# A change to a kernel

A Trainium2 kernel in Tile. Each change is traced through the code before it is run; then its result is given, and at the end why.

## The inputs

From the reference program:

~~~python
D_MODEL = 1024
BATCH = 1
SEQ = 256
DEPTH = 2
CTX_LEN = 256
GRID_W = 64
N_MIXERS = 2
D_FF = 4 * D_MODEL
S5_GROUP_CH = 16
S5_GROUPS = D_MODEL // S5_GROUP_CH
S5_STATE = 64
S5_DT_MIN = 1e-3
S5_DT_MAX = 1e-1
GDN_KEY_HEADS = 8
GDN_VALUE_HEADS = 16
GDN_HEAD_DIM = 128
GDN_QK_DIM = GDN_KEY_HEADS * GDN_HEAD_DIM
GDN_V_DIM = GDN_VALUE_HEADS * GDN_HEAD_DIM
GDN_CHUNK = 64
GDN_CONV = 5
GDN_IN_DIM = 2 * GDN_QK_DIM + 2 * GDN_V_DIM + 4 * GDN_VALUE_HEADS
N_S5_LAYERS = (DEPTH + 1) // 2
N_GDN_LAYERS = DEPTH // 2
NORM_EPS = 1e-6
kernel_name = 'hybrid_s5_gated_deltanet_dit'
~~~

The reference program's inputs, by name, type and shape:

~~~text
x: float32 [1, 256, 1024]
c: float32 [1, 1024]
ctx: float32 [1, 256, 1024]
c_ctx: float32 [1024]
ada_w: float32 [2, 1024, 6144]
ada_b: float32 [2, 6144]
norm1_w: float32 [2, 1024]
norm2_w: float32 [2, 1024]
mlp_w1: float32 [2, 1024, 4096]
mlp_w2: float32 [2, 4096, 1024]
s5_lam_re: float32 [1, 2, 64, 64]
s5_lam_im: float32 [1, 2, 64, 64]
s5_log_dt: float32 [1, 2, 64]
s5_b_re: float32 [1, 2, 64, 64, 16]
s5_b_im: float32 [1, 2, 64, 64, 16]
s5_c_re: float32 [1, 2, 64, 16, 64]
s5_c_im: float32 [1, 2, 64, 16, 64]
s5_d: float32 [1, 1024]
s5_w_glu: float32 [1, 1024, 2048]
gdn_w_in: float32 [1, 1024, 6208]
gdn_conv_w: float32 [1, 5, 4096]
gdn_a_log: float32 [1, 2, 16]
gdn_dt_bias: float32 [1, 2, 16]
gdn_onorm_w: float32 [1, 128]
gdn_w_out: float32 [1, 2048, 1024]
final_norm_w: float32 [1024]
~~~

## The kernel

This version passes the check below. Parts that the changes do not touch are left out, as marked.

~~~python
from contextlib import ExitStack
import numpy as np
import concourse.bass as bass
import concourse.tile as tile
from concourse import mybir
from concourse._compat import with_exitstack
F32 = mybir.dt.float32
F32R = mybir.dt.float32r
F16 = mybir.dt.float16
BF16 = mybir.dt.bfloat16
AF = mybir.ActivationFunctionType
OP = mybir.AluOpType
class Clock:
# ... lines 14 to 31 left out
    def region(self, ap):
        lo = ap.offset
        if len(ap.ap):
            row = ap.ap[0][0]
            lo = lo % row if row > 0 and str(ap.space) != "MemoryType.DRAM" else 0
        hi = a = lo
# ... lines 38 to 54 left out
    def ready(self, ap):
        t = self.access(ap)
        lo, hi = self.region(ap)
        for a, b, e, *_ in self.wr.get(ap.tensor.name, ()):
            if a <= hi and lo <= b:
                t = max(t, e)
        return t
    def later(self, ap, eng):
        t = 0.0
        lo, hi = self.region(ap) if eng != "tensor" else (0, 1 << 30)
        for L in (self.wr, self.rd):
            for x in L.get(ap.tensor.name, ()):
                if x[0] <= hi and lo <= x[1]:
# ... lines 68 to 89 left out
    def done(self, ap, t, write, eng=None, start=0.0):
# ... lines 91 to 93 left out
        if write:
            lo, hi = self.region(ap)
            self.note(self.wr.setdefault(ap.tensor.name, []), lo, hi, t, eng, start)
        elif self.fill:
            self.note(self.rd.setdefault(ap.tensor.name, []), *self.region(ap), t, eng, start)
    def note(self, w, lo, hi, t, eng, start):
        if self.fill:
            for x in w:
                if lo <= x[0] and x[1] <= hi and x[3] == eng:
                    t, start = max(t, x[2]), max(start, x[4])
        w[:] = [x for x in w if x[0] < lo or x[1] > hi or self.fill and x[3] != eng][-24:] + [(lo, hi, t, eng, start)]
# ... lines 105 to 116 left out
    def shift(self, d):
# ... lines 118 to 120 left out
        for x in (self.wr, self.rd):
            for n in x:
                x[n] = [(lo, hi, t + d, eng, start + d) for lo, hi, t, eng, start in x[n]]
# ... lines 124 to 137 left out
    def issue(self, eng, op, args, kw):
# ... lines 139 to 155 left out
        else:
# ... lines 157 to 181 left out
            else:
                psum = any(bass.MemoryType.PSUM in str(x.space) for x in ins)
                extra = sum(hasattr(kw.get(k), "ap") for k in ("scale", "bias"))
# ... lines 185 to 264 left out
        self.gen, self.prio, self.after, self.eng = gen, prio, [a for a in after if a], eng
# ... lines 266 to 269 left out
    while live and not (until and all(t.end is not None for t in until)):
# ... lines 271 to 321 left out
def host_layout(i):
# ... lines 323 to 333 left out
    def rows(v):
        return v.reshape(2, 8, 2, 4, 64).transpose(2, 4, 0, 1, 3).reshape(128, 64)
    lam = [rows(a[n][0]) for n in ("s5_lam_re", "s5_lam_im")]
    lam.append(rows(np.broadcast_to(a["s5_log_dt"][0][:, :, None], (2, 64, 64))))
# ... lines 338 to 377 left out
class K:
    def __init__(self, ctx, tc, ins, outs):
        self.tc, self.nc, self.I, self.O = tc, Timed(tc), ins, outs
# ... lines 381 to 383 left out
        self.row = self.pool(ctx, "row", 2)
# ... lines 385 to 391 left out
    def pool(self, ctx, name, bufs, **kw):
        return ctx.enter_context(self.tc.tile_pool(name=name, bufs=bufs, **kw))
    def bank(self, name, tag="bank", **kw):
# ... lines 395 to 397 left out
    def rpow(self, ss, n, scale):
        nc = self.nc
        m = self.row.tile([128, n], F32, name="ms")
        nc.vector.tensor_scalar(m, ss, scale, EPS, op0=OP.mult, op1=OP.add)
# ... lines 402 to 404 left out
    def ada_init(self, pool):
# ... lines 406 to 409 left out
        nc.scalar.activation(th, cc, AF.Tanh, scale=0.5)
# ... lines 411 to 430 left out
    def ada(self, l, b, pool):
# ... lines 432 to 452 left out
        row = pool.tile([128, 512], F32, name="arow", tag="adab", bufs=1)
        nc.scalar.copy(row, acc)
# ... lines 455 to 462 left out
        for v in range(2):
            dst = self.mcol[l][:, 2 * b + v].rearrange("p s (j q) -> p j q s", j=2)
            nc.scalar.copy(dst, src[:, v, :, :, :, 0])
        yield
    def ada_steps(self, l, b, pool):
        ld, mm = self.ada_load(l, b), self.ada(l, b, pool)
        for kt in range(8):
# ... lines 470 to 472 left out
            next(mm)
            next(mm)
            yield
        for _ in mm:
            yield
    def s5_powers(self, lam):
        nc = self.nc
        W = 64
# ... lines 481 to 499 left out
        def exp_parts(x):
            th = t()
            nc.scalar.activation(th, x, AF.Tanh, scale=1.0 / 16)
# ... lines 503 to 529 left out
        sn, cs, sh = t(), t(), t()
        nc.scalar.activation(sn, ang, AF.Sin)
        nc.scalar.activation(cs, carg, AF.Sin)
        nc.scalar.activation(sh, ang, AF.Sin, scale=0.5)
# ... lines 534 to 543 left out
        tt(mag, cs, OP.mult, ar)
# ... lines 545 to 556 left out
        mr = tt(em, cs, OP.mult)
# ... lines 558 to 619 left out
    def s5_w(self, b):
# ... lines 621 to 625 left out
        for d in range(2):
            yield from self.Wslots.take()
            tmp = self.bank("wtmp", "scan", bufs=1).rearrange("p (g t c) -> p g t c", g=8, t=4)
            W = self.W[b, d] = E.tile([128, 8, 8, 16], F32, name="W", bufs=NW)
            self.mul_bc(nc.vector, W, tmp, eb[:, :, :, d], bc[:, :, d], d == 0)
            nc.scalar.copy(W0[:, d, 0:8], W[:, :, 7 if d == 0 else 0])
# ... lines 632 to 634 left out
    def s5_in(self, b):
        nc = self.nc
        for d in range(2):
            Sin = []
            for q in range(2):
# ... lines 640 to 644 left out
                nc.scalar.copy(s.rearrange("p a b -> p (a b)"), tp)
# ... lines 646 to 661 left out
            if d == 0:
                nc.scalar.copy(C[:, :, :, 1:32], xv[:, :, :, 0:31])
                nc.scalar.copy(L, xv[:, :, :, 31:63])
            else:
                nc.scalar.copy(C[:, :, :, 0:31], xv[:, :, :, 1:32])
                nc.scalar.copy(L[:, :, :, 0:31], xv[:, :, :, 33:64])
                nc.scalar.copy(L[:, :, :, 31:32], xv[:, :, :, 0:1])
# ... lines 669 to 674 left out
    def s5_v(self, b, Vv, eng, late):
# ... lines 676 to 685 left out
        nc.scalar.activation(C0, bc[:, 0], AF.Identity, scale=self.nsg)
# ... lines 687 to 695 left out
    def s5_k(self, p, late):
# ... lines 697 to 700 left out
        for e in range(2):
# ... lines 702 to 715 left out
            nc.scalar.copy(strip[:, e], sp[:, 0:480])
# ... lines 717 to 728 left out
        for e in range(2):
# ... lines 730 to 737 left out
            nc.scalar.copy(self.yT[:, b], yp)
# ... lines 739 to 741 left out
    def s5_xn(self):
# ... lines 743 to 756 left out
        for s in range(2):
            for t in range(2):
                nc.scalar.activation(xn[:, :, s, t], xt[:, s, t].rearrange("p (g c) -> p g c", c=16), AF.Identity,
                                     scale=r[:, 2 * s + t:2 * s + t + 1])
# ... lines 761 to 767 left out
    def s5_u(self, pool):
# ... lines 769 to 781 left out
        nc.scalar.copy(md.rearrange("p a g s -> p a s g"), mp[:, 0:256].rearrange("p (a s g) -> p a s g", a=2, s=2))
# ... lines 783 to 790 left out
    def s5_scan(self, lo, hi):
        V = self.nc.vector
        for n in range(lo, hi):
            def at(n, swap=False):
                v = self.X[n // 32][:, :, :, 0]
                rs, ds, cs = v.ap[1][0], v.ap[2][0], 32
                n = n % 32
                return bass.AP(tensor=v.tensor, offset=v.offset + cs * n + (rs if swap else 0),
                               ap=[list(v.ap[0]), [-rs if swap else rs, 2], [ds + cs * (31 - 2 * n), 2], [1, 32]])
# ... lines 800 to 806 left out
    def s5_out(self, b, s):
        nc = self.nc
        Hs = self.late.tile([128, 2, 2, 4, 32], F32, name="Hs", bufs=NHS)
        for ri in range(2):
            for g2 in range(2):
                src = self.X[s][g2 * 64:g2 * 64 + 64, ri, :, :, 4 * b:4 * b + 4].rearrange("p d c g -> p d g c")
                (nc.vector.tensor_copy if (s and g2) else nc.scalar.copy)(Hs[ri * 64:ri * 64 + 64, :, g2], src)
# ... lines 814 to 873 left out
class K2(K):
    def wsplit(self, src, shape, eng, pin=False):
# ... lines 876 to 879 left out
        lo = self.wr.tile([128, 1024], F32R, name="wlo", tag="wlo", bufs=self.nlo)
        ops = [nc.scalar.copy(hi, raw), eng.tensor_tensor(lo, raw, hi.bitcast(F32), op=OP.subtract)]
# ... lines 882 to 885 left out
        return v(hi), v(lo)
# ... lines 887 to 891 left out
    def gate_bcast(self, l, vec, streams, scale, gates, name, tag=None, pool=None, row=None, late=False):
        nc = self.nc
        b, h = divmod(vec, 2)
        row = row if row is not None else (pool or gates).tile([128, 512], F32, name=name + "r", **(dict(tag="Hs" if pool is self.late else "hf", bufs=2) if pool else {}))
        nc.sync.dma_start(row, self.arow[l, b])
        out = {}
        for s in streams:
            sel = (C_SELX, C_SELC)[s]
            g = out[s] = gates.tile([128, 1024], F32, name=f"{name}{s}", **(dict(tag=name) if pool else {}))
            for jj in range(2):
# ... lines 902 to 905 left out
                if late:
                    self.pin(i)
                    self.pin(nc.scalar.mul(o, ps, scale))
                else:
                    nc.vector.tensor_scalar(o, ps, scale, None, op0=OP.mult)
# ... lines 911 to 917 left out
    def split_out(self, h, hi, lo, eng):
        self.nc.scalar.copy(hi, h)
        eng.tensor_tensor(lo, h, hi.bitcast(F32), op=OP.subtract)
# ... lines 921 to 932 left out
    def norm_cols(self, pool, tp, x, dg, mod, s, out, t, half, eng, acts=(1, 3)):
# ... lines 934 to 941 left out
        for q in range(4):
            a, b = [m[:, s, 4 * half + q:4 * half + q + 1] for m in mod]
            if q in acts:
                nc.scalar.activation(hf[:, q], tp[:, q * 128:q * 128 + 128], AF.Identity, scale=a, bias=b)
# ... lines 946 to 956 left out
    def w_split(self, blocks):
        nc = self.nc
        for _, shape, *dst in blocks:
# ... lines 960 to 965 left out
            hi, lo = dst or [self.wr.tile([128, 1024], F32R, name=n, tag=n, bufs=self.nhi) for n in ("whi", "wlo")]
            nc.scalar.copy(hi, raw)
            n = 4 if self.loeng[0] is self.loeng[1] is nc.gpsimd else 2
            for j in range(n):
                h = slice(j * 1024 // n, (j + 1) * 1024 // n)
                self.loeng[2 * j // n].tensor_tensor(lo[:, h], raw[:, h], hi[:, h].bitcast(F32), op=OP.subtract)
            self.wslot.give()
            (self.wout if dst else self.wq).append([t.rearrange("p (a b) -> p a b", a=shape[0]) for t in (hi, lo)])
# ... lines 974 to 979 left out
    def y_split(self, s, b):
# ... lines 981 to 984 left out
        nc.scalar.copy(nat(self.yh), src)
# ... lines 986 to 988 left out
    def glu(self, s, pool):
# ... lines 990 to 992 left out
        for cg in range(4):
# ... lines 994 to 1007 left out
            for i in range(2):
                th = self.gl.tile([128, 256], F32, name="gth", bufs=2)
                nc.scalar.activation(th, ps[i][:, 256:512], AF.Tanh, scale=0.5)
                m = self.gl.tile([128, 256], F32, name="gm", bufs=2)
                nc.vector.scalar_tensor_tensor(m, th, 1.0, ps[i][:, 0:256], op0=OP.add, op1=OP.mult)
                cs = slice(cg * 256, cg * 256 + 256)
                x = self.xr[2 * s + i][:, cs]
                nc.gpsimd.tensor_tensor(m, m, g1[:, cs], op=OP.mult)
                nc.vector.tensor_tensor(x, x, m, op=OP.add)
    def mlp(self, pool, hh, hl, xr, gate, order, done):
# ... lines 1018 to 1021 left out
        def second(g, h1):
            h1h, h1l = h1
            ws = self.stream.get(4)
            for t in order:
                for dh in range(2):
                    ps = self.bank("w2")
                    for ft in range(4):
                        wh, wl = ws[ft]
                        sl = slice(t * 128, t * 128 + 128)
                        cs = slice(dh * 512, dh * 512 + 512)
                        self.mm3(ps, h1h[:, ft, sl], h1l[:, ft, sl], wh[:, 0, cs], wl[:, 0, cs], ft == 0, ft == 3, nt == 2 and g == 7)
                    a = pool.tile([128, 512], F32, name="ma", bufs=2)
                    nc.vector.tensor_tensor(a, ps, gate[t][:, cs], op=OP.mult)
                    (nc.gpsimd if g < 7 else nc.vector).tensor_tensor(xr[t][:, cs], xr[t][:, cs], a, op=OP.add)
# ... lines 1036 to 1078 left out
    def final(self, pool, xl, t):
# ... lines 1080 to 1089 left out
        for h in range(2):
            c = slice(512 * h, 512 * h + 512)
            if h == 0:
                nc.scalar.activation(y[:, c], z[:, c], AF.Identity, scale=r)
# ... lines 1094 to 1096 left out
def s5_phase(ctx, k):
    nc = k.nc
    with ExitStack() as cs:
        ck, ce = ExitStack(), ExitStack()
        k.ps = cs.enter_context(k.tc.tile_pool(name="ps5", bufs=4, space=bass.MemoryType.PSUM))
        k.mid = mid = k.pool(ck, "mid", 1, side="right")
        k.long = k.pool(cs, "long", 1)
# ... lines 1104 to 1110 left out
        def ecs(b):
# ... lines 1112 to 1120 left out
            nc.scalar.copy(k.ec[b].rearrange("p a b c d -> p (a b c d)"), p)
# ... lines 1122 to 1159 left out
        more = [(0, 1), (0, 2)]
# ... lines 1161 to 1171 left out
        for b, after in ((0, []), (1, []), (2, []), (3, [0]), (4, [1]), (7, [2])):
# ... lines 1173 to 1185 left out
        k.late = k.pool(cs, "late", 1, reuse_waits="tile")
# ... lines 1187 to 1194 left out
            V[b] = T(vgen(b), 1, [V[4], Ec[b]], "gpsimd")
        for p in range(NV // 2, 4):
            Kk[p] = T(k.s5_k(p, mid), 2, [V[2 * p + 1]], "tensor")
        for b in range(8):
            outs.append(T(k.s5_out(b, 0), 1, [Kk[b // 2], scan[0]] + outs[-1:], "tensor"))
        rest = drive(k.clock, rest + scan + [V[b] for b in range(NV, 8)] + [Kk[p] for p in range(NV // 2, 4)] + outs,
                     until=outs + scan + [a1, a2, lds])
        ck.close()
        k.clock.behind["vector"] = k.laststep.name
        res = k.pool(ctx, "res", 1, side="right", reuse_waits="tile")
        xr = [res.tile([128, 1024], F32, name=f"xr{t}") for t in range(4)]
        for t in range(4):
            nc.sync.dma_start(xr[t], k.I["ctx" if t < 2 else "x"][t % 2 * 128:t % 2 * 128 + 128])
        cg = ctx.enter_context(ExitStack())
        k.glu_init(k.pool(cg, "glu", 1, side="right", reuse_waits="tile"), xr)
        blocks = [(k.I["w_glu"][cg, t], (2, 512)) for s in range(2) for cg in range(4) for t in range(4)]
        ld, sp = T(k.w_load(blocks), 0, [], "sync"), T(k.w_split(blocks), 0, [], "scalar")
        ys = [[], []]
        for b in range(8):
            ys[0].append(T(k.y_split(0, b), 0, [], "scalar"))
        for b in range(8):
            outs.append(T(k.s5_out(b, 1), 1, [Kk[b // 2], scan[1]] + outs[-1:], "tensor"))
            ys[1].append(T(k.y_split(1, b), 0, [outs[-1]], "scalar"))
        glu = T(k.glu(0, k.late), 4, [], "tensor")
        rest = drive(k.clock, rest + outs + ys[0] + ys[1] + [glu, ld, sp], until=ys[1] + [glu])
    return xr, cg, rest
NEG = -1e30
M_INC, M_U, M_A, M_ID, M_OFF, M_G, NCONST2 = 0, 128, 256, 896, 960, 1024, 1026
NPR, NT, NQK, NCH, NHI, NRB, LZ = 1, 2, 4, 3, 2, 3, 2
NEARLY = 10
MS = (0, 1, 1, 0, 2, 3, 3, 2)
GDN0 = 803.4465179647354
def host_consts2():
    c = np.zeros((128, NCONST2), np.float32)
    p = np.arange(128) % 64
    J, I = p[:, None], np.arange(64)[None, :]
    for d in range(2):
        c[:, M_INC + 64 * d:M_INC + 64 * d + 64] = np.where((I >= J, I <= J)[d], 0.0, NEG)
        a, b = (J, I) if d == 0 else (I, J)
        c[:, M_U + 64 * d:M_U + 64 * d + 64] = (I == J) | ((a % 2 == 0) & (b == a + 1))
        i, j = (J, I) if d == 0 else (I, J)
        for n, s in enumerate((2, 4, 8, 16, 32)):
            m = (i // (2 * s) == j // (2 * s)) & (i % (2 * s) >= s) & (j % (2 * s) < s)
            o = M_A + 64 * (5 * d + n)
            c[:, o:o + 64] = m | (I == J)
    c[:, M_ID:M_ID + 64] = I == J
    c[:, M_OFF:M_OFF + 64] = -1.0 * (I != J)
    r = np.arange(128)
    c[:, M_G] = np.where(r % 32 >= 16, 0.0, np.where(r < 64, -1.0, 1.0))
    c[:, M_G + 1] = (r % 32 < 16) & (r >= 64)
    return c
def host_layout2(i):
    out = host_weights(i)
    out["consts2"] = np.ascontiguousarray(host_consts2(), dtype=np.float32)
    return out
class K3(K2):
    def gdn_init(self, pool):
        nc, V, G = self.nc, self.nc.vector, self.nc.gpsimd
        P = self.g = pool
        c2 = self.c2 = P.tile([128, NCONST2], F32, name="c2")
        nc.sync.dma_start(c2, self.I["consts2"])
        self.cw = P.tile([128, 32, 5], F32, name="cw")
        nc.sync.dma_start(self.cw, self.I["conv"])
        self.onh = P.tile([128, 1], F32, name="on")
        nc.sync.dma_start(self.onh, self.I["onorm"])
        self.pp, self.npp = [], 0
        for n in range(2):
            t = P.tile([128, 524], F32, name=f"pp{n}")
            self.pin(G.memset(t, 0.0))
            self.pp.append(t)
        self.id16 = P.tile([128, 64], F16, name="id16")
        self.pin(G.tensor_copy(self.id16, c2[:, M_ID:M_ID + 64]))
        self.idm2 = P.tile([128, 128], F16, name="idm2")
        self.pin(G.tensor_scalar(self.idm2, self.ident, -2.0, None, op0=OP.mult))
        self.id1k = P.tile([128, 64], F32, name="id1k")
        self.pin(G.tensor_scalar(self.id1k, c2[:, M_ID:M_ID + 64], 1024.0, None, op0=OP.mult))
        V.tensor_scalar(self.cw, self.cw, 0.5, None, op0=OP.mult)
        V.tensor_scalar(self.onh, self.onh, 0.5, None, op0=OP.mult)
        self.nb, self.lo = [], []
        for n in range(2):
            for L, name in ((self.nb, "nb"), (self.lo, "lo")):
                L.append(P.tile([128, 8, 128], F16, name=f"{name}{n}"))
        self.cb = [self.bank(f"c{n}", f"c{n}", bufs=1) for n in range(3)]
        self.cp = [(b[:, 0:128], b[:, 128:256], b[:, 256:384]) for b in self.cb] + [tuple(b[:, 384:512] for b in self.cb)]
        self.nhi, self.loeng = NHI, (G, V)
        self.wslot, self.hslot, self.wq = Slots(4), Slots(NHI), []
        self.cslot, self.fslot = Slots(2), Slots(2)
        self.pslots, self.nproj = [Slots(NPR), Slots(1)], 0
# ... lines 1283 to 1289 stand in the diff
        return bass.AP(tensor=v.tensor, offset=v.offset, ap=[list(v.ap[0]), [2 * ms, 2], [-ms, 2], [1, n]])
    def gdn_gates(self, tmp, o):
        nc, V, G = self.nc, self.nc.vector, self.nc.gpsimd
        P, c2 = self.g, self.c2
        gc = tmp.tile([128, 2], F32, name="gc")
        nc.sync.dma_start(gc, self.I["gcol"])
        ps, slot = o.pop("ps"), o.pop("slot")
        room = iter(("ub0", "ub1", "ub0", "ub1", "ub0", "ub1", "N", "N"))
        def t():
            tag = next(room)
            return (self.gb.tile([128, 512], F32, name="gt", tag=tag) if tag == "N" else
                    self.gw.tile([128, 512], F32, name="gt", tag=tag, bufs=NRB))
        gs, gm = c2[:, M_G:M_G + 1], c2[:, M_G + 1:M_G + 2]
        s, a, e = t(), t(), t()
        V.tensor_scalar(s, ps, gs, gc[:, 0:1], op0=OP.mult, op1=OP.add)
        slot.give()
        V.scalar_tensor_tensor(a, s, -1.0, s, op0=OP.mult, op1=OP.max)
        nc.scalar.activation(e, a, AF.Exp, scale=-1.0)
        yield
        z, z2 = t(), t()
        q, r = a, t()
        V.tensor_scalar(z, e, 2.0, None, op0=OP.add)
        V.reciprocal(z, z)
        V.tensor_tensor(z, z, e, op=OP.mult)
        V.tensor_tensor(z2, z, z, op=OP.mult)
        yield
        V.tensor_scalar(r, z2, 2.0 / 15, None, op0=OP.mult)
        for k in (13, 11, 9, 7, 5, 3):
            V.scalar_tensor_tensor(r, r, 2.0 / k, z2, op0=OP.add, op1=OP.mult)
        yield
        V.scalar_tensor_tensor(q, r, 2.0, z, op0=OP.add, op1=OP.mult)
        V.scalar_tensor_tensor(q, s, 0.0, q, op0=OP.max, op1=OP.add)
        ea = tmp.tile([128, 1], F32, name="ea")
        self.pin(nc.scalar.activation(ea, gc[:, 1:2], AF.Exp))
        co = tmp.tile([128, 1], F32, name="co")
        V.tensor_scalar(ea, ea, 1.0, None, op0=OP.add)
        V.tensor_tensor(ea, ea, gm, op=OP.mult)
        V.tensor_tensor(co, gs, ea, op=OP.subtract)
        lg = e
        V.tensor_scalar(lg, q, co, None, op0=OP.mult)
        GR = z2
        V.tensor_copy(GR[0:64], lg[0:64])
        m = z
        for d in range(2):
            r = slice(64 + 32 * d, 96 + 32 * d)
            G.memset(m[r], 1.0)
            G.memset(m[r, (0 if d == 0 else 63):512:64], 0.0)
            f = lambda x: x[r] if d == 0 else bass.AP(tensor=x.tensor, offset=x[r].offset + 511, ap=[list(x[r].ap[0]), [-1, 512]])
            V.tensor_tensor_scan(f(GR), f(m), f(lg), 0.0, op0=OP.mult, op1=OP.add)
        self.grd = self.dram.tile([2, 16, 512], F32, name="grd")
        for d in range(2):
            for h2 in range(2):
                r = 64 + 32 * d + h2
                dst = bass.AP(tensor=self.grd.tensor, offset=self.grd.offset + 8192 * d + 64 * h2, ap=[[1024, 8], [128, 8], [1, 64]])
                nc.sync.dma_start(dst, GR[r:r + 16:2].rearrange("p (c i) -> p c i", i=64))
        yield
        tp = self.tr("gtp")
        for b in range(4):
            nc.tensor.transpose(tp[:, b * 128:b * 128 + 128], GR[:, b * 128:b * 128 + 128], self.ident)
        lp = self.tr("glp")
        for k in range(8):
            for d in range(2):
                c = k if d == 0 else (3 - k if k < 4 else 11 - k)
                last = c * 64 + (63 if d == 0 else 0)
                o = k * 32 + d * 16
                nc.tensor.matmul(lp[:, o:o + 16], GR[64:128, last:last + 1].to_broadcast([64, 128]),
                                 self.ident[64:128, 64 + 32 * d:64 + 32 * d + 16], start=(k == 0 and d == 0), stop=(k == 7 and d == 1),
                                 skip_group_check=True)
        gt = t().rearrange("p (a b c d) -> p a b c d", a=4, b=2, c=2)
        V.tensor_copy(gt.rearrange("p a b c d -> p (a b c d)"), tp)
        gl = t()[:, 0:256].rearrange("p (a b c) -> p a b c", a=8, b=2)
        V.tensor_copy(gl.rearrange("p a b c -> p (a b c)"), lp[:, 0:256])
        self.gp = P.tile([128, 4, 2, 16], F32, name="gpn")
        V.tensor_tensor(self.gp, gt[:, :, 1, :, 0:16], gt[:, :, 0, :, 0:16], op=OP.subtract)
        self.egl = P.tile([128, 8, 2, 16], F32, name="egl")
        nc.scalar.activation(self.egl, gl, AF.Exp)
        gn = tmp.tile([128, 4, 2, 16], F32, name="gn")
        V.tensor_copy(gn, gt[:, :, 1, :, 0:16])
        self.egs = P.tile([128, 4, 2, 16], F32, name="egs")
        self.vsc = P.tile([128, 4, 2, 16], F32, name="vsc")
        pr = lambda x: x.rearrange("p (a b) h -> p a b h", a=2)
        glv = gl.rearrange("p (k e) d h -> p k e d h", e=2)
        for par in range(2):
            h = slice(64 * par, 64 * par + 64)
            for eo in range(2):
# ... lines 1375 to 1377 left out
                V.tensor_tensor(pr(self.vsc[h, :, eo]), pr(glv[h, :, eo, d]), src(self.gp), op=OP.subtract)
        nc.scalar.activation(self.egs, self.egs, AF.Exp)
        nc.scalar.activation(self.vsc, self.vsc, AF.Exp)
        self.egs = self.egs.rearrange("p a b h -> p (a b) h")
        self.neg = P.tile([128, 8, 16], F32, name="neg")
        G.tensor_scalar(self.neg, self.egs, -1.0, None, op0=OP.mult)
        self.vsc = self.vsc.rearrange("p a b h -> p (a b) h")
        yield
    def gdn_proj(self, streams, out):
# ... lines 1387 to 1392 left out
        ps = self.bank("proj", "pr", bufs=NPR) if slot is self.pslots[0] else self.cb[-self.pslots.index(slot)]
# ... lines 1394 to 1402 left out
    def conv_silu(self, st, ct, lat_only, out):
# ... lines 1404 to 1414 left out
        if not lat_only:
            nc.scalar.copy(pp[:, 2:258], ps[:, 0:256])
        nc.scalar.copy(latv(pp), seg(ps[:, 0:256] if lat_only else ps[:, 256:512]))
        slot.give()
        a, b = (260 if lat_only else 2), 522
        nc.scalar.activation(acc[:, a:b], pp[:, a:b], AF.Identity, scale=w(2))
# ... lines 1421 to 1436 left out
    def post_qk(self, p, q, st, ps):
        nc, V = self.nc, self.nc.vector
        W = self.gw
        nb, name = (4, 2)[q], "kq"[q]
# ... lines 1441 to 1447 left out
        for b in range(nb):
            nc.tensor.transpose(tp[:, b * 128:b * 128 + 128], fc[:, b * 128:b * 128 + 128], self.ident)
        kn = st[name + "n"] = W.tile([128, nb, 128], F32, name=name + "n", bufs=1 if q else NQK)
        nc.scalar.copy(kn.rearrange("p a b -> p (a b)"), tp[:, 0:nb * 128])
# ... lines 1452 to 1454 left out
        ss = W.tile([128, nb], F32, name=name + "ss")
        rs = W.tile([128, nb], F32, name=name + "rs")
        sq = W.tile([128, 128], F32, name="sq", bufs=1)
        for b in range(nb):
            nc.scalar.activation(sq, kn[:, b], AF.Square, accum_out=ss[:, b:b + 1])
        V.tensor_scalar(ss, ss, EPS, None, op0=OP.add)
        nc.gpsimd.tensor_tensor(rs, ss, self.mhalf[:, 0:nb], op=OP.pow)
# ... lines 1462 to 1464 left out
        for b in range(nb):
            nc.scalar.activation(kn[:, b], kn[:, b], AF.Identity, scale=rs[:, b:b + 1])
        yield
        tp = self.tr("kTp")
        for b in range(nb):
            nc.tensor.transpose(self.placed(tp[:, b // 2 * 256:b // 2 * 256 + 256], b % 2), kn[:, b], self.ident)
        kt = st[name + "t"] = W.tile([128, 2 * nb, 64], F32, name=name + "t", bufs=NQK)
        nc.scalar.copy(kt.rearrange("p a b -> p (a b)"), tp[:, 0:nb * 128])
        yield
    def prep_kk(self, p, st):
        nc, V = self.nc, self.nc.vector
        W = self.gw
# ... lines 1477 to 1489 left out
        nc.scalar.copy(kqs.rearrange("p a b -> p (a b)"), kk[:, 256:384])
        yield
    def post_v(self, p, h2, st, ps):
        nc, V = self.nc, self.nc.vector
        W = self.gw
# ... lines 1495 to 1501 left out
        nc.scalar.copy(vs, t.rearrange("p (a b) -> p a b", a=4))
        self.fslot.give()
        yield
    def post_z(self, p, h2, st, ps):
# ... lines 1506 to 1509 left out
        nc.scalar.activation(th, z[:, 0:256], AF.Tanh, scale=0.5)
# ... lines 1511 to 1513 left out
    def gdn_t(self, p, d, st):
        nc, V, G = self.nc, self.nc.vector, self.nc.gpsimd
        W, B, c2 = self.gw, self.gb, self.c2
        tb = lambda name: self.bank(name, f"t{d}", bufs=1)
        B8 = lambda x: x.rearrange("p (c i) -> p c i", i=64)
        B42 = lambda x: x.rearrange("p (m h i) -> p m h i", m=4, h=2)
        mask = lambda n: c2[:, n:n + 64].unsqueeze(1).to_broadcast([128, 8, 64])
        halves = [slice(0, 64), slice(64, 128)]
        X = B.tile([128, 512], F32, name="X")
        for h in halves:
            src = bass.AP(tensor=self.grd.tensor, offset=self.grd.offset + (8 * d + p) * 1024 + 2 * h.start,
                          ap=[[0, 64], [256, 4], [1, 128]])
            nc.sync.dma_start(X[h].rearrange("p (m e) -> p m e", m=4), src)
        yield
        G.tensor_tensor(B8(X), B8(X), mask(M_INC + 64 * d), op=OP.add)
        V.tensor_tensor(B42(X), B42(X), self.gp[:, :, d, 2 * p:2 * p + 2].unsqueeze(3).to_broadcast([128, 4, 2, 64]), op=OP.subtract)
        nc.scalar.activation(X, X, AF.Exp)
        yield
        N = B.tile([128, 512], F32, name="N")
        V.tensor_tensor(B42(N), B42(X), st["kks"].unsqueeze(2).to_broadcast([128, 4, 2, 64]), op=OP.mult)
        G.tensor_tensor(B8(N), B8(N), mask(M_ID), op=OP.add)
        yield
        ibd = st["ibd", d] = W.tile([128, 2, 2, 64], F32, name=f"ibd{d}", bufs=NRB)
        U = B.tile([128, 512], F16, name="U", tag=f"U{d}")
        V.tensor_tensor(B8(U), B8(N), mask(M_U + 64 * d), op=OP.mult)
        nb, lo = self.nb[d], self.lo[d]
        for h in halves:
            nc.scalar.copy(nb[h, :, h], B8(N)[h])
        yield
        for h in halves:
            G.tensor_tensor(lo[h, :, h], B8(N)[h], nb[h, :, h], op=OP.subtract)
        G.tensor_tensor(ibd, B42(X)[:, 2:4], st["kqs"].unsqueeze(2).to_broadcast([128, 2, 2, 64]), op=OP.mult)
        def bd(out, l, r, first, last):
            for b in range(8):
                cs = slice(64 * b, 64 * b + 64)
                nc.tensor.matmul(out[:, cs], l[:, b], r[:, cs], start=first and b == 0, stop=last and b == 7, skip_group_check=True)
        def quad(out, l, r):
            for b in range(8):
                cs = slice(64 * b, 64 * b + 64)
                for h in halves:
                    nc.tensor.matmul(out[h, cs], l[h, cs], r[h, cs] if r is not self.id16 else r[h], start=b == 0, stop=b == 7, skip_group_check=True)
        for n in range(5):
            T = B.tile([128, 512], F16, name="T", tag=f"T{d}", bufs=1)
            V.transpose(T, U)
            yield
            ap = tb("ap")
            bd(ap, nb, T, True, True)
            A = B.tile([128, 512], F16, name="A", tag=f"A{d}", bufs=1)
            V.tensor_tensor(B8(A), B8(ap), mask(M_A + 64 * (5 * d + n)), op=OP.mult)
            yield
            up = tb("up")
            quad(up, A, U)
            U = B.tile([128, 512], F16, name="U", tag=f"U{d}")
            nc.scalar.copy(U, up)
            yield
        tp = tb("tp")
        quad(tp, U, self.id16)
        T0 = B.tile([128, 512], F16, name="T0", tag=f"T{d}", bufs=1)
        nc.scalar.copy(T0, tp)
        yield
        ep = tb("ep")
        bd(ep, nb, T0, True, False)
        bd(ep, lo, T0, False, False)
        nc.tensor.matmul(ep, self.idm2, T0, start=False, stop=True, skip_group_check=True)
        E = B.tile([128, 512], F16, name="E", tag=f"A{d}", bufs=1)
        V.scalar_tensor_tensor(B8(E), B8(ep), 1024.0, self.id1k.unsqueeze(1).to_broadcast([128, 8, 64]), op0=OP.mult, op1=OP.add)
        yield
        wp = tb("wp")
        quad(wp, E, U)
        U1 = B.tile([128, 512], F16, name="U1", tag=f"T{d}", bufs=1)
        V.scalar_tensor_tensor(U1, wp, 1.0 / 1024, U, op0=OP.mult, op1=OP.add)
        yield
        wp = tb("wp")
        quad(wp, E, U1)
        u = W.tile([128, 512], F32, name=f"ub{d}", bufs=NRB)
        V.scalar_tensor_tensor(u, wp, 1.0 / 1024, U, op0=OP.mult, op1=OP.add)
        st["ub", d] = B42(u)
        yield
    def gdn_chain(self, p, h2, st):
        nc, V = self.nc, self.nc.vector
        W = self.gw
        kt, qt, kn, vs = st["kt"], st["qt"], st["kn"], st["vs", h2]
        x = (2 * p + h2) % NCH
        ks, *kv = self.cp[x]
        vp = ks
        hd = 2 * p + h2
        col = lambda x, n: x[:, n, hd:hd + 1]
        new = lambda name, shape, bufs=1: W.tile(shape, F32, name=f"{name}{x}", bufs=bufs)
        mm = lambda o, l, r: nc.tensor.matmul(o, l, r, start=True, stop=True, skip_group_check=True)
        S = None
        for n in range(8):
            cs = (n, 3 - n if n < 4 else 11 - n)
            rows = [slice(64 * (c % 2), 64 * (c % 2) + 64) for c in cs]
            ms, lat = MS[n], n >= 4
            if S is None:
                r0 = vs[:, ms]
            else:
                for d in range(2):
                    mm(ks[rows[d]], kt[:, cs[d]], S[:, d])
                r0 = new("r0", [128, 128])
                V.scalar_tensor_tensor(r0, ks, col(self.neg, n), vs[:, ms], op0=OP.mult, op1=OP.add)
                if lat:
                    qs = self.tr("qs")[:, 0:128]
                    for d in range(2):
                        mm(qs[rows[d]], qt[:, cs[d] - 4], S[:, d])
                yield
            for d in range(2):
# ... lines 1621 to 1628 stand in the diff
            if lat:
                oa = oacc[:, ms - 2]
                if n < 6:
                    nc.scalar.activation(oa, qs, AF.Identity, scale=col(self.egs, n))
                else:
                    V.scalar_tensor_tensor(oa, qs, col(self.egs, n), oa, op0=OP.mult, op1=OP.add)
                vn = new("vn", [128, 128])
# ... lines 1636 to 1654 stand in the diff
                                               op0=OP.mult, op1=OP.add)
                S = Sn
                yield
            if lat:
                op = self.tr("op")[:, 0:128]
                for d in range(2):
                    mm(op[rows[d]], st["ibd", d][rows[d], cs[d] // 2 - 2, h2], vn[rows[d]])
                V.tensor_tensor(oa, oa, op, op=OP.add)
                yield
    def gdn_read(self, p, st, heads=(0, 1), keep=None):
        nc, V = self.nc, self.nc.vector
        W = self.gw
        n = len(heads)
        oss = W.tile([128, n, 2], F32, name="oss")
        on = W.tile([128, n, 2, 128], F32, name="onb", bufs=1)
        for i, h2 in enumerate(heads):
            for m in range(2):
                nc.scalar.activation(on[:, i, m], st["o", h2][:, m], AF.Square, accum_out=oss[:, i, m:m + 1])
        yield
        orr = self.rpow(oss.rearrange("p a b -> p (a b)"), 2 * n, 1.0 / 128)
        yield
        for i, h2 in enumerate(heads):
            for m in range(2):
                nc.scalar.activation(on[:, i, m], st["o", h2][:, m], AF.Identity, scale=orr[:, 2 * i + m:2 * i + m + 1])
            self.oslot[(2 * p + h2) % NCH].give()
        yield
        t = self.tr("ot")
        for m in range(2):
            for i in range(n):
                nc.tensor.transpose(self.placed(t[:, 256 * i:256 * i + 256], m), on[:, i, m], self.ident)
        for i, h2 in enumerate(heads):
            yo = W.tile([128, 256], F32, name="yo", bufs=1)
            V.scalar_tensor_tensor(yo, t[:, 256 * i:256 * i + 256], self.onh, st["zs", h2], op0=OP.mult, op1=OP.mult)
            if keep is None:
                nc.sync.dma_start(self.od[2 * p + h2], yo)
            else:
                yield
                keep[2 * p + h2] = self.o_split(yo, (("kks", 2), (("qc", "qn")[h2], 1)))
        yield
    def o_split(self, o, room=(("cacc", 2), ("cth", 2))):
        oh, ol = [self.gw.tile([128, 256], F32R, name=n, tag=t, bufs=b) for n, (t, b) in zip(("oh", "ol"), room)]
        self.nc.scalar.copy(oh, o)
        self.oeng.tensor_tensor(ol, o, oh.bitcast(F32), op=OP.subtract)
        return oh, ol
    def placed(self, v, m):
        return bass.AP(tensor=v.tensor, offset=v.offset + 128 * m, ap=[list(v.ap[0]), [64 * (2 * (m ^ 1) + 1 - 2 * m), 2], [1, 64]])
    def gdn_out(self, h, keep):
        nc = self.nc
        if h not in keep:
            yield from self.fslot.take()
        while not self.wq:
            yield HOLD
        wh, wl = self.wq.pop(0)
        if h == 0:
            self.wo = [self.tr("wo"), self.bank("wo", "t0", bufs=1), self.bank("wo", "t1", bufs=1), self.bank("wo", "pr", bufs=NPR)]
        if h in keep:
            oh, ol = keep[h]
        else:
            o = self.gw.tile([128, 256], F32, name="of", tag="fc")
            nc.sync.dma_start(o, self.od[h])
            yield
            oh, ol = self.o_split(o)
            yield
        for t in range(2):
            sl = slice(t * 128, t * 128 + 128)
            for dh in range(2):
                self.mm3(self.wo[2 * t + dh], oh[:, sl], ol[:, sl], wh[:, dh], wl[:, dh], h == 0, h == 15, h == 15)
            if t:
                if h not in keep:
                    self.fslot.give()
                self.hslot.give()
            yield
    def gdn_result(self, pool, sc, h1):
        nc, V = self.nc, self.nc.vector
        row = lambda name, n: self.row.tile([128, n], F32, name=name, bufs=2)
        cols = lambda dh: slice(dh * 512, dh * 512 + 512)
        m = {}
        def gated(t, dh):
            x = m[t, dh] = pool.tile([128, 512], F32, name="wom", bufs=4)
            self.pin(V.tensor_tensor(x, self.wo[2 * t + dh], self.g3[:, cols(dh)], op=OP.mult))
        def added(t, dh):
            x = self.xl[t][:, cols(dh)]
            self.pin(V.tensor_tensor(x, x, m[t, dh], op=OP.add))
            self.half_squares(self.xl[t], xn[t], ss[t], dh)
        def root(t):
            nc.gpsimd.tensor_tensor(r[t], ms[t], self.mhalf[:, 0:1], op=OP.pow)
        def diag(t):
            nc.gpsimd.tensor_scalar(dg[t], self.ident, r[t], None, op0=OP.mult)
        xn = [pool.tile([128, 1024], F32, name="xn", bufs=2) for _ in range(2)]
        dg = [pool.tile([128, 128], F32, name="dg", bufs=2) for _ in range(2)]
        ss, ms, r = [row("ss2", 2) for _ in range(2)], [row("ms1", 1) for _ in range(2)], [row("rstd1", 1) for _ in range(2)]
        pin = lambda t, i: None if t else self.pin(i)
        mean = lambda t, dh: pin(t, self.half_mean(ss[t], ms[t], dh))
        for dh in range(2):
            gated(0, dh)
            added(0, dh)
        self.g4 = self.gate_bcast(1, 5, (0,), 1.0, self.end, "g4", "t", late=True)[0]
        gated(1, 0)
        mean(0, 0)
        gated(1, 1)
        mean(0, 1)
        root(0)
        added(1, 0)
        diag(0)
        added(1, 1)
        for half in range(2):
            for t in range(2):
                tp = self.bank("ntp", f"t{t}", bufs=1) if half else self.cb[t]
                self.norm_cols(pool, tp, self.xl[t], dg[t], (sc, self.mcol[1][:, 3]), 0, h1, t, half,
                               V, ((3,), (1, 3))[half])
                if half == t == 0:
                    mean(1, 0)
                    mean(1, 1)
                    root(1)
                    diag(1)
    def tail_init(self, hp, end):
        self.xl = [end.tile([128, 1024], F32, name=f"xl{t}") for t in range(2)]
        for t in range(2):
            self.nc.sync.dma_start(self.xl[t], self.xd[t])
        yield
        self.g3 = self.gate_bcast(1, 2, (0,), 1.0, end, "g3", "t", row=self.pp[0][:, 0:512])[0]
# ... lines 1776 to 1782 stand in the diff
        full, lat = (None,), (1,)
        I, T = self.I, Task
        st, blocks, pj, tasks, o = [dict() for _ in range(8)], [], [], [], {}
        ago = lambda L, n: L[-n] if len(L) >= n else []
        tt, ch, rd, zz, fl, qq = [], [], [], [], [], []
        keep, self.oeng = {}, self.nc.gpsimd
        def proj(src, cols, prio, out):
            blocks.append((src, (8, 128)))
            pj.append(T(self.gdn_proj(cols, out), prio, pj[-1:], "tensor"))
            tasks.append(pj[-1])
            return pj[-1]
        def queries(p):
            x = {}
            j = proj(I["w_in"][p], lat, 4, x)
            qq.append(T(self.post_qk(p, 1, st[p], x), 3, [j] + ago(ch, NQK), "scalar"))
            tasks.append(qq[-1])
        def gates(p):
            zz.append([])
            for h2 in range(2):
                x = {}
                j = proj(I["w_in"][8 + 2 * p + h2], lat, 4, x)
                zz[p].append(T(self.post_z(p, h2, st[p], x), 3, [j] + ago(rd, 2), "scalar"))
            tasks.extend(zz[p])
        def read(p):
            if p < 7:
                rd.append([T(self.gdn_read(p, st[p]), 2, ch[p] + zz[p], "gpsimd")])
            else:
                rd.append([T(self.gdn_read(p, st[p], (h2,), keep), 2, [ch[p][h2], zz[p][h2]] + rd[p - 1], "gpsimd") for h2 in range(2)])
            tasks.extend(rd[p])
        kq = []
        def keys(p):
            x = {}
            j = proj(I["w_in"][24 + p], full, 4, x)
            kq.append(T(self.post_qk(p, 0, st[p], x), 3, [j] + ago(ch, NQK), "scalar"))
            tasks.append(kq[-1])
        def gate():
            j = proj(I["w_gate"], (1, 0), 0, o)
            g.append(T(self.gdn_gates(tmp, o), 0, [j], "vector"))
            g.append(j)
        g = []
        for c in "qqg":
            {"q": lambda: queries(len(qq)), "k": lambda: keys(len(kq)), "g": gate}[c]()
        g, j = g
        def alone():
            self.loeng = (self.nc.gpsimd,) * 2
            yield
        tasks.append(T(alone(), 0, [j], "gpsimd"))
        zero = T(self.gdn_zero(), 3, [j], "gpsimd")
        tasks += [g, zero]
        gates(0)
        for p in range(8):
            if len(kq) <= p:
                keys(p)
            k = kq[p]
            if len(qq) <= p:
                queries(p)
            kk = T(self.prep_kk(p, st[p]), 3, [k, qq[p]] + ago(tt, 2), "tensor")
            v = []
            for h2 in range(2):
                x = {}
                j = proj(I["w_in"][32 + 2 * p + h2], full, 4, x)
                v.append(T(self.post_v(p, h2, st[p], x), 3, [j] + ago(ch, NRB), "scalar"))
            tt.append([T(self.gdn_t(p, d, st[p]), 1, [g, zero, kk] + ago(tt, 1)[d:d + 1] + ago(ch, NRB), "gpsimd") for d in range(2)])
            for h2 in range(2):
                fl.append(T(self.gdn_chain(p, h2, st[p]), 0, tt[p] + [v[h2]] + ([fl[-NCH]] if len(fl) >= NCH else []), "tensor"))
            ch.append(fl[-2:])
            tasks += [kk] + v + tt[p] + ch[p]
            if p >= LZ:
                if p > LZ:
                    gates(p - LZ)
                read(p - LZ)
        for p in range(8 - LZ, 8):
            gates(p)
            read(p)
        blocks += [(I["w_out"][h], (2, 512)) for h in range(16)]
        wo = [pj[-1]]
        for h in range(16):
            wo.append(T(self.gdn_out(h, keep), 5, wo[-1:] + (rd[7][h - 14:h - 13] if h > 13 else rd[h // 2]) + tt[7], "tensor"))
        tasks += wo[1:]
        self.wout = []
# ... lines 1863 to 1882 left out
def tile_backbone(ctx, tc, *args):
# ... lines 1884 to 1886 left out
    I = ins
# ... lines 1888 to 1892 left out
    cp = ctx.enter_context(ExitStack())
    k.ps = cp.enter_context(k.tc.tile_pool(name="ps0", bufs=5, space=bass.MemoryType.PSUM, reuse_waits="tile"))
# ... lines 1895 to 1927 left out
    cp.close()
    cp = ctx.enter_context(ExitStack())
    k.ps = cp.enter_context(k.tc.tile_pool(name="ps1", bufs=1, space=bass.MemoryType.PSUM, reuse_waits="tile"))
# ... lines 1931 to 1940 left out
    with ExitStack() as c2:
# ... lines 1942 to 1945 left out
        cp.close()
# ... lines 1947 to 1973 left out
~~~

## The check

Each version is built for the chip and then run in the instruction-level simulator with its race detector on. The run must end, and the outputs must be finite and agree with the reference within bounds. A version can fail by a data race, a semaphore race, a deadlock, NaN or inf, wrong values, a read of memory that it has not written, or a refusal by the build. The simulator fills memory that was never written with NaN and refuses most reads of bytes that still belong to an earlier tile. Tile gives a tile its slot at its first write; tiles of one tag take their slots in the order in which the code first writes them, while other ready work may be reordered; a deadlock over slots is found when the kernel is built. The race detector takes semaphore waits and drains, with what follows from them, as order. Queue order serves between TensorE's matmuls and transposes, except in the row-tile case below; on another engine it does not order a compute instruction's write after an earlier compute instruction's read, whatever the distance. It also counts as data races, when nothing orders them, two engines on one PSUM bank and 32-partition quadrant, reads included; two matmuls from different row tiles of one tiling mode into one bank and quadrant; and two Pool instructions in which different Q7 cores both read or both write the same 16 partitions, the cores being counted from each operand's start partition. A wait on an engine's compute instruction covers its earlier compute instructions. Most reads of SBUF or PSUM bytes last written under another tensor's name are refused, padding included.

## Change 1, to the kernel above

~~~diff
--- before.py
+++ after.py
@@ -1283,7 +1283,7 @@
         self.oslot = [Slots(1) for _ in range(NCH)]
         self.v2 = []
         for x in range(NCH):
-            self.v2.append([P.tile([128, 2, 128], F32, name=f"v2{x}{n}") for n in range(2)])
+            self.v2.append([P.tile([128, 128], F32, name=f"v2{x}{n}") for n in range(2)])
     def swapped(self, x, h, d, n):
         v = x[h, 1, d]
         ms = x.ap[1][0]
@@ -1621,8 +1621,7 @@
                 mm(vp[rows[d]], st["ub", d][rows[d], cs[d] // 2, h2], r0[rows[d]])
             if n < 7:
                 v2 = self.v2[x][n % 2]
-                for d in range(2):
-                    nc.scalar.activation(v2[rows[d], d], vp[rows[d]], AF.Identity, scale=self.vsc[rows[d], n, hd:hd + 1])
+                nc.scalar.activation(v2, vp, AF.Identity, scale=col(self.vsc, n))
             if n == 4:
                 yield from self.oslot[x].take()
                 oacc = st["o", h2] = new("oa", [128, 2, 128])
@@ -1636,19 +1635,11 @@
                 nc.scalar.copy(vn, vp)
             yield
             if n < 7:
-                if x < 3:
-                    kvw = self.cb[x][:, 128:384]
-                    mm(kvw, kn[:, ms], v2.rearrange("p d e -> p (d e)"))
-                else:
-                    for d in range(2):
-                        mm(kv[d], kn[:, ms], v2[:, d])
+                for d in range(2):
+                    mm(kv[d], kn[rows[d], ms], v2[rows[d]])
                 Sn = new("S", [128, 2, 128], 2)
                 if S is None:
-                    if x < 3:
-                        nc.scalar.copy(Sn.rearrange("p d e -> p (d e)"), kvw)
-                    else:
-                        for d in range(2):
-                            nc.scalar.copy(Sn[:, d], kv[d])
+                    nc.scalar.copy(Sn.rearrange("p d e -> p (d e)"), self.cb[x][:, 128:384])
                 else:
                     for d in range(2):
                         V.scalar_tensor_tensor(Sn[:, d], S[:, d], self.egl[:, n, d, hd:hd + 1], kv[d],
@@ -1776,7 +1767,7 @@
         yield
         self.end = end
     def gdn_zero(self):
-        for t in self.nb + self.lo + [t for v in self.v2 for t in v]:
+        for t in self.nb + self.lo:
             self.pin(self.nc.gpsimd.memset(t, 0.0))
             yield
     def gdn_phase(self, tmp, gb, hp, new):
~~~

### Trace

1. The hunks in order.
- Hunk 1: each `v2` tile shrinks from `[128, 2, 128]` to `[128, 128]` F32 in pool `P`; six tiles, names unchanged.
- Hunk 2: two ScalarE activations on 64-partition halves become one activation over all 128 partitions, reading `vp` (PSUM, `cb[x][:, 0:128]`) with scale `col(self.vsc, n)`.
- Hunk 3a: one matmul with K = 128 into `cb[x][:, 128:384]` becomes two matmuls with K = 64, `mm(kv[d], kn[rows[d], ms], v2[rows[d]])`, into `cb[x][:, 128:256]` and `cb[x][:, 256:384]`.
- Hunk 3b: the first-trip copy always reads `self.cb[x][:, 128:384]`; the `x < 3` branches go.
- Hunk 4: `gdn_zero` no longer clears the `v2` tiles.

2. The dropped branches. `NCH` is 3 by `NPR, NT, NQK, NCH, NHI, NRB, LZ = 1, 2, 4, 3, 2, 3, 2`, and `x = (2 * p + h2) % NCH` lies in 0..2. The `else` arms never ran, and `self.cb[x]` exists for each x. `self.cp[x]` is `(b[:, 0:128], b[:, 128:256], b[:, 256:384])` of `cb[x]`, so `kv[0]` and `kv[1]` together are columns 128:384, the range that the copy reads.

3. The loop indices, from `cs = (n, 3 - n if n < 4 else 11 - n)` and `rows = slice(64 * (c % 2), ...)`:
- n = 0: cs = (0, 3), rows[0] = 0:64, rows[1] = 64:128.
- n = 1: cs = (1, 2), rows[0] = 64:128, rows[1] = 0:64.
- n = 3: cs = (3, 0), rows 64:128 and 0:64.
- n = 4: cs = (4, 7), rows 0:64 and 64:128.
- n = 6: cs = (6, 5), rows 0:64 and 64:128; this is the last trip with `n < 7`.
The sum of the two chunk indices is 3 or 11, odd, so the two directions always take opposite halves and together cover 128 partitions.

4. Is `vp` fully written before the wide activation? `mm(vp[rows[d]], st["ub", d][rows[d], cs[d] // 2, h2], r0[rows[d]])` runs for d = 0 and 1, and by step 3 it writes partitions 0:64 and 64:128 of columns 0:128. Each has `start=True`, which clears bits and leaves data. The read `nc.scalar.activation(v2, vp, ...)` therefore meets written words only, on every trip.

5. The scale. `col` is `x[:, n, hd:hd + 1]`, so `col(self.vsc, n)` is a `[128, 1]` SBUF pointer, the union of the two old slices `self.vsc[rows[d], n, hd:hd + 1]`. `self.vsc` is written for both `par` halves and both `eo`, then passed through `AF.Exp` whole. A PSUM input, an SBUF output and a per-partition scale are legal for ScalarE. Values per partition equal the old ones.

6. Does `v2` still need the memset? Before, the halves `v2[rows[1 - d], d]` were never written by the activation and had to be zero for the K = 128 contraction. For slot `n % 2` the rows are fixed, so those zeros stayed. Now the activation writes all 128 × 128 elements of `v2[x][n % 2]` before the matmuls of the same trip read it, under the same name. No unwritten byte is read, and the removed Pool memsets carried the order memset → first activation on those tiles, which has no object left. `zero` still clears `nb` and `lo` and still gates `tt`.

7. The arithmetic. Old: `kvw[:, d]` = sum over 128 partitions of `kn[:, ms]ᵀ · v2[:, d]`, where only `rows[d]` are nonzero. New: sum over `rows[d]` of `kn[rows[d], ms]ᵀ · v2[rows[d]]`. These are the same sum. Shapes: lhsT `[64, 128]`, rhs `[64, 128]`, both starting at partition 0 or both at 64, output `[128, 128]`. M = 128 matches the 128 partitions of `kv[d]`, and 128 fp32 columns fit a bank. The second `start=True` clears the bits of the bank, but the first result is complete and nothing accumulates on it, so its data stands.

8. The two new matmuls as neighbours on TensorE. The Trainium skill, page "TensorE: Matmul & The Clock Gate", states that the row tile follows the start partition of the operands and the column tile follows the start partition of the output. At n = 0: d = 0 reads partitions 0:64, tile (0, 0), 64 rows by 128 columns; d = 1 reads partitions 64:128, tile (64, 0), same size. These are two row tiles of one tiling mode. Outputs: `cb[x][:, 128:256]` and `cb[x][:, 256:384]`, bytes 512..1023 and 1024..1535 of one `bank(f"c{n}", ...)` tile, both on partitions 0:128, hence all four quadrants of one bank.

9. Does anything order them? They are written back to back in `for d in range(2)`, with no instruction between. Both wait on the same activation that writes `v2` and on the earlier readers of the bank; between two TensorE instructions on one bank Tile keeps queue order only, so no semaphore wait is put from d = 0 to d = 1. That leaves queue order, and the check states that queue order does not serve across row tiles of one tiling mode and counts two matmuls from such row tiles into one bank and quadrant as a data race. The Trainium skill, page "PSUM — Partial Sum Buffer", states the same for the chip: different row tiles must not access one bank at the same time, and software has to keep them apart; disjoint columns in the bank do not help. The pair races on every trip n = 0..6 of every chain.

10. Why the `vp` pair is different. `mm(vp[rows[d]], ...)` also uses row tiles 0 and 64 in one bank, but its outputs are partitions 0:64 and 64:128, quadrants {0, 1} against {2, 3}, so no bank × quadrant is shared. The pair `mm(ks[rows[d]], kt[:, cs[d]], S[:, d])` contracts over 128 partitions, one row tile. The old `kvw` matmul was one instruction with K = 128, and the zero padding of `v2` was what made that possible.

11. Readers of the bank. The ScalarE copy at n = 0 and the VectorE `scalar_tensor_tensor` on `kv[d]` later depend on the matmul that wrote their columns, and pairs of different engines on one tile's bank are serialized by Tile. The d = 0 reader against the d = 1 matmul is such a cross-engine pair and gets its wait.

12. Space and slots. SBUF use falls by 6 × 512 bytes per partition; PSUM tiles, tags and `Slots` are untouched, so no new wait on a slot arises. The `Clock` cost code is left out and affects order only.

13. Weighing. Coverage, values, shapes and space close in steps 4 to 7 and 12. The fault of steps 8 and 9 is independent of schedule: it arises at the first chain, p = 0, h2 = 0, n = 0, in bank `c0`, where the two K = 64 matmuls from row tiles 0 and 64 write the same bank and quadrants with queue order alone. The build should accept the kernel, and the race detector should report this pair as a PSUM bank conflict.

Verdict before the run: it fails with a data race (chance of passing: 6 in 100).

### Result

The version failed with a data race.

~~~text
PsumBankConflict: PSUM bank conflict (core 0): PE WRITE(c0_6466) and the earlier PE WRITE(c0_6466) both use PSUM bank 0, partitions 0-31, and nothing orders them: the earlier instruction is PE instruction #4676 and engine PE is only synchronized with PE instructions through #4657. PSUM collision: two Tensor Engine matmuls from different row tiles (stationary operands at SBUF partitions 0 and 64, tiling mode 64x128) write the same PSUM bank quadrant (partitions 0-127 and 0-127) without ordering. The PE array runs different row tiles of one tiling mode concurrently; on trn2 this is NRT error 1004 (PSUM_COLLISION) at 4 or more fp32 columns per matmul and silently wrong sums at 1-2 columns.
Prior Instruction I-8132 :  PE Matmult wait:S[Activation_49]>=584 out=[dt.float32@c0_6466_set+128:[[512, 128], [1, 128]]] in=[dt.float32@v200_6469_set:[[128, 64], [1, 128]], dt.float32@kn_6956_set:[[512, 64], [1, 128]]] start_tensor_calc=True stop_tensor_calc=True tile_size=(64, 128) tile_position=(0, 0) 
Current Instruction I-8133 :  PE Matmult out=[dt.float32@c0_6466_set+256:[[512, 128], [1, 128]]] in=[dt.float32@v200_6469_set+8192:[[128, 64], [1, 128]], dt.float32@kn_6956_set+32768:[[512, 64], [1, 128]]] start_tensor_calc=True stop_tensor_calc=True tile_size=(64, 128) tile_position=(64, 0)  update:S[PE_49]+=3
~~~

## Trying a fix

Steps 8 and 9 found this: I-8132 at tile_position (0, 0) and I-8133 at (64, 0) are the `kv` pair in `c0`; I-8133 carries no wait. A reader of `kv[0]` between them supplies the order; the K = 64 form stays.

~~~diff
--- before.py
+++ after.py
@@ -1636,11 +1636,10 @@
             yield
             if n < 7:
+                Sn = new("S", [128, 2, 128], 2)
                 for d in range(2):
                     mm(kv[d], kn[rows[d], ms], v2[rows[d]])
-                Sn = new("S", [128, 2, 128], 2)
-                if S is None:
-                    nc.scalar.copy(Sn.rearrange("p d e -> p (d e)"), self.cb[x][:, 128:384])
-                else:
-                    for d in range(2):
+                    if S is None:
+                        nc.scalar.copy(Sn[:, d], kv[d])
+                    else:
                         V.scalar_tensor_tensor(Sn[:, d], S[:, d], self.egl[:, n, d, hd:hd + 1], kv[d],
                                                op0=OP.mult, op1=OP.add)
~~~

Each `kv[0]` result is now read by ScalarE or VectorE before the d = 1 matmul is traced. That reader waits for the first matmul, and Tile's same-bank rule makes the second matmul wait for the reader, despite disjoint columns. The next trip's matmuls follow through `Sn`. No tile, bank or slot is added. The remaining risk is a changed schedule in left-out code exposing another conflict; the printed `vp`, `op` and `quad` pairs use separate quadrants. Chance of passing: 88 in 100.

The patched version passed the check.

The pass confirms that a reader of `kv[0]` between the two matmuls supplies the missing order; the patched version was not run on a chip. The patch cures the fault: the second matmul now starts after the first has been read. It gives up the single wide first-trip copy. The wait covers the reader as well as the first matmul, since the reader and the second matmul also share the bank.

## Why change 1 failed

The deciding rule comes from the check: queue order does not order matmuls of different row tiles of one tiling mode into one bank and quadrant. The Trainium skill, page "PSUM — Partial Sum Buffer", agrees. Before the change, zero-padded `v2` and a single matmul over 128 partitions protected these lines.

A chip would be harmed too: at 128 fp32 columns, above the page's threshold of 4, the collision raises error 1004.

The trace in hindsight. Steps 8 and 9 decided it, and they hold. Step 13 placed the first report rightly. Step 11's rule, that Tile serializes two engines on one tile's bank, is what the repair rests on, and the patched version's pass fits it. Step 8 took `bank` as one bank from a left-out body; the message confirms it. Steps 4 to 7 are supported by the patched version, which keeps the wide activation, the smaller `v2`, the K = 64 matmuls and the dropped memsets. The trace named no second fault, and the run showed none.

To carry over. When two matmuls of one tiling mode come from different row tiles, as when a zero-padded K = 128 matmul is split into K = 64 matmuls on operands starting at partitions 0 and 64, check whether their outputs share a PSUM bank and quadrant. If they do, a semaphore wait or a drain, or what follows from one, has to order them; disjoint columns and TensorE queue order do not keep different row tiles apart.
